# A change to a kernel

A Trainium2 kernel in raw Bass. Each change is traced through the code before it is run; then its result is given, and at the end why.

## The inputs

From the reference program:

~~~python
D_MODEL = 1024
BATCH = 1
SEQ = 256
DEPTH = 2
CONV_DIM = 512
CONV_WIDTH = 3
RET_HEADS = 4
RET_HEAD_DIM = 128
RET_DIM = RET_HEADS * RET_HEAD_DIM
GLA_HEADS = 4
GLA_KEY_HEAD_DIM = 64
GLA_VAL_HEAD_DIM = 128
GLA_KEY_DIM = GLA_HEADS * GLA_KEY_HEAD_DIM
GLA_VAL_DIM = GLA_HEADS * GLA_VAL_HEAD_DIM
GLA_GATE_RANK = 16
GLA_GATE_TAU = 16.0
N_BRANCHES = 3
CHUNK = 64
D_FF = (((8 * D_MODEL + 2) // 3 + 255) // 256) * 256
ROPE_BASE = 10000.0
EPS = 1e-6
IN_COLS = 3 * CONV_DIM + 4 * RET_DIM + 2 * GLA_KEY_DIM + 2 * GLA_VAL_DIM + GLA_GATE_RANK + N_BRANCHES * D_MODEL
GRID_W = 64
CTX_LEN = 256
CONV_K = 31
MLSTM_HEADS = 4
MLSTM_DIM = 1024
MLSTM_HEAD_DIM = MLSTM_DIM // MLSTM_HEADS
MLSTM_CHUNK = 64
M_INIT = -1e30
ATTN_HEADS = 8
ATTN_KV_HEADS = 2
ATTN_GROUP = ATTN_HEADS // ATTN_KV_HEADS
ATTN_HEAD_DIM = 64
ATTN_DIM = ATTN_HEADS * ATTN_HEAD_DIM
KV_DIM = ATTN_KV_HEADS * ATTN_HEAD_DIM
Q_BLOCK = 128
ROPE_THETA = 10000.0
D_FF_2 = 2816
FFN_CONV_K = 3
N_BRANCH = 3
def setup_inputs(seed=0):
    out = dict(first_inputs(seed))
    for name, value in second_inputs(seed + 1).items():
        if name != "x":
            out[name + "_2"] = value
    return out
def setup_inputs(seed=0):
    import zlib
    import numpy as np
    out = dict(_drawn_inputs(seed))
    spreads = {}
    factors = {'ada_b_2': 4.141,
     'norm1_w_2': 8.0,
     'norm2_w_2': 8.0,
     'branch_gate_b_2': 8.0,
     'conv_dw_b_2': 8.0,
     'conv_ln_w_2': 8.0,
     'conv_ln_b_2': 8.0,
     'mlstm_norm_w_2': 8.0,
     'q_norm_w_2': 8.0,
     'k_norm_w_2': 8.0,
     'ffn_conv_b_2': 8.0}
    for name, (base, spread) in spreads.items():
        noise = np.random.default_rng([zlib.crc32(name.encode()), seed]).standard_normal(out[name].shape)
        drawn = base * np.exp(spread * noise) if base else spread * noise
        out[name] = jnp.asarray(drawn.astype(out[name].dtype))
    for name, factor in factors.items():
        out[name] = (out[name] * factor).astype(out[name].dtype)
    return out
~~~

## The kernel

This version passes the check below. Parts that the changes do not touch are left out, as marked.

~~~python
import numpy as np
import concourse.bass as bass
from concourse import mybir
from concourse.alu_op_type import AluOpType as ALU
F32 = mybir.dt.float32
F32R = mybir.dt.float32r
I32 = mybir.dt.int32
ACT = mybir.ActivationFunctionType
AX_X = mybir.AxisListType.X
P = 128
D = 1024
KD = D // P
SEQ = 256
T2 = 2 * SEQ
X_PIECES = 4
CTX, LAT = (0, SEQ), (SEQ, T2)
DEPTH = 2
# ... lines 18 to 23 left out
FF = 2816
NFF = FF // P
# ... lines 26 to 35 left out
UNIT = 8
RAW, SPLIT = 3, 4
MODS = 6
ADA_LAYER = MODS * KD
ADA_UNITS = DEPTH * ADA_LAYER
ADA_SLOTS = 6
ADA_COLS = D // 4
GATES = list(range(3 * KD))
POST1, MID1, PRE1 = 3 * KD, 3 * KD + 1, 3 * KD + 2
FFNS = list(range(3 * KD + 3, 3 * KD + 3 + NFF))
POST2, MID2, PRE2 = FFNS[-1] + 1, FFNS[-1] + 2, FFNS[-1] + 3
N_PLACES = PRE2 + 1
def spread(n, places):
    out = [0] * N_PLACES
    for i in range(n):
        out[places[i * len(places) // n]] += 1
# ... lines 52 to 60 stand in the diff
        counts[MID2] += 4
        counts[PRE2] += 2
    assert sum(counts) == ADA_LAYER
    at, n = [], l * ADA_LAYER
    for more in counts:
        at.append(list(range(n, n + more)))
        n += more
# ... lines 68 to 88 left out
    def put(name, array, layer, cols, rows=None):
        out.append(Tile(name, array, layer, full if rows is None else rows, cols))
# ... lines 91 to 239 left out
    def put(block):
        nonlocal n
        blocks[n // UNIT, :, n % UNIT, :block.shape[1]] = block
        n += 1
# ... lines 244 to 262 left out
    def put(name, n):
        nonlocal at
        out[name] = (at, n)
        at += n
# ... lines 267 to 307 left out
        elif name in ("q_norm_w_2", "k_norm_w_2"):
# ... lines 309 to 360 left out
class Expect:
    def __init__(self, engine):
        self.engine, self.seen = engine, {}
    def need(self, sem, more=1):
        self.seen[sem.name] = self.seen.get(sem.name, 0) + more
        self.engine.wait_ge(sem, self.seen[sem.name])
    def later(self, sem, more):
        self.seen[sem.name] = self.seen.get(sem.name, 0) + more
        return self.seen[sem.name]
class Chain:
    def __init__(self, engine, sem):
        self.engine, self.sem, self.n = engine, sem, 0
    def do(self, instruction):
        instruction.then_inc(self.sem, 1)
        self.n += 1
        return self.n
    def settle(self, n=None):
        self.engine.wait_ge(self.sem, self.n if n is None else n)
# ... lines 379 to 383 left out
        self.bank, self.before, last_out = [], [], {}
# ... lines 385 to 417 left out
PLACE = Place()
# ... lines 419 to 442 left out
def mixer_stack_kernel(nc, stream, vectors, consts, decay, gla_masks, positions, x_in, ctx_in, out):
    names = set()
    class Region:
        def __init__(self, start, size):
            self.at, self.end = start, start + size
        def put(self, name, shape, dtype=F32):
            size = 4 * int(np.prod(shape[1:]))
            size += -size % 32
            assert self.at + size <= self.end, (name, self.at + size - self.end)
            assert name not in names
            names.add(name)
            t = nc.alloc_sbuf_tensor_at(name, shape, dtype, offset=self.at)
            self.at += size
            return t
        def view(self):
            return Region(self.at, self.end - self.at)
        def part(self, size):
            self.at += size
            assert self.at <= self.end
            return Region(self.at - size, size)
# ... lines 463 to 471 left out
    w_hi = sbuf.put("w_hi", [P, SPLIT, UNIT * P], F32R)
    w_lo = sbuf.put("w_lo", [P, SPLIT, UNIT * P], F32R)
# ... lines 474 to 476 left out
    hl = sbuf.put("hl", [P, 2, KD, T2], F32R)
# ... lines 478 to 483 left out
    work = R0.view().put("work", [P, KD, T2])
    mix = R1.view().put("mix", [P, KD, T2])
# ... lines 486 to 496 left out
    zrow = e.put("zrow", [P, SEQ + 2])
    r = R0.view()
    rq_raw = r.put("rq_raw", [P, RH, 2, SEQ])
# ... lines 500 to 506 stand in the diff
    r = R1.view()
    g_acc = r.put("g_acc", [P, GH, 3, P])
# ... lines 509 to 521 left out
    ada_rows = zrow[:, 0:ADA_COLS]
    r = RY.view()
    y1 = r.put("y1", [P, 2, 12, SEQ], F32R)
# ... lines 525 to 531 left out
    hid = r.put("hid", [P, 2, NFF, SEQ], F32R)
# ... lines 533 to 584 left out
    def query_roots(j):
        return p_sb[:, 0, :] if j % 2 else sd[:, :]
    def gate_rows(b, f):
# ... lines 588 to 594 stand in the diff
    ada_loaded = [sem(f"ada_loaded{i}") for i in range(ADA_SLOTS)]
    ada_used = sem("ada_used")
    ada_rows_out = sem("ada_rows_out")
# ... lines 598 to 602 left out
    tile_done = sem("tile_done")
    tile_out = sem("tile_out")
    x_loaded = [sem(f"x_loaded{i}") for i in range(X_PIECES)]
    ctx_loaded, vec_loaded, ones_loaded, cst_loaded, tables_loaded, stored = [
        sem(n) for n in ("ctx_loaded", "vec_loaded", "ones_loaded", "cst_loaded", "tables_loaded", "stored")]
    trig_args, trig_done = [
        sem(n) for n in ("trig_args", "trig_done")]
    eps_ready, half_ready, silu_c_ready = [
        sem(n) for n in ("eps_ready", "half_ready", "silu_c_ready")]
    x_ready = sem("x_ready")
    sq_tile = sem("sq_tile")
    sq_ready, stat_ready, std_ready = [
        sem(n) for n in ("sq_ready", "stat_ready", "std_ready")]
    norm_rows, hi_done, h_ready = [
        sem(n) for n in ("norm_rows", "hi_done", "h_ready")]
    rot_done, qk_ready = [
        sem(n) for n in ("rot_done", "qk_ready")]
    score_done, ret_a_ready, ret_o_done, ret_o_out = [
        sem(n) for n in ("score_done", "ret_a_ready", "ret_o_done", "ret_o_out")]
    logit_done, logit_out, logit_ln = [
        sem(n) for n in ("logit_done", "logit_out", "logit_ln")]
    lev_diff, lev_exp, lev_rows, lev_done, lev_taken = [
        sem(n) for n in ("lev_diff", "lev_exp", "lev_rows", "lev_done", "lev_taken")]
    gla_o_done, gla_o_out = [
        sem(n) for n in ("gla_o_done", "gla_o_out")]
    conv_used = sem("conv_used")
    mean_done, centred = [
# ... lines 630 to 637 stand in the diff
        sem(n) for n in ("ff_rows", "ff_hi", "ff_ready")]
    cin_used, cy_ready, ln_rows = [
        sem(n) for n in ("cin_used", "cy_ready", "ln_rows")]
    aq_scaled, aq_rot, aq_ready = [
        sem(n) for n in ("aq_scaled", "aq_rot", "aq_ready")]
    av_turned, av_out = [
        sem(n) for n in ("av_turned", "av_out")]
    a_score, a_neg, a_exp, a_prob = [
        sem(n) for n in ("a_score", "a_neg", "a_exp", "a_prob")]
    a_turned, a_pt, a_o_done, a_o_hi, a_o_out = [
        sem(n) for n in ("a_turned", "a_pt", "a_o_done", "a_o_hi", "a_o_out")]
    mg_turned, pre_ready, lsg_ln, lsg_ready = [
        sem(n) for n in ("mg_turned", "pre_ready", "lsg_ln", "lsg_ready")]
    fsum_done, gcol_ready, rows_turned, rows_ready = [
        sem(n) for n in ("fsum_done", "gcol_ready", "rows_turned", "rows_ready")]
    m_score, m_score_out, mx_done = [
        sem(n) for n in ("m_score", "m_score_out", "mx_done")]
    w_arg, w_exp, w_ready, m_acc = [
        sem(n) for n in ("w_arg", "w_exp", "w_ready", "m_acc")]
    em_in, em_out, m_taken, head_done = [
        sem(n) for n in ("em_in", "em_out", "m_taken", "head_done")]
    merge2_used = sem("merge2_used")
    fc_mid, fc_rows, fc_gate = [
        sem(n) for n in ("fc_mid", "fc_rows", "fc_gate")]
    ff2_rows, ff2_hi, ff2_ready = [
        sem(n) for n in ("ff2_rows", "ff2_hi", "ff2_ready")]
    dve_chain, act_chain = [
        sem(n) for n in ("dve_chain", "act_chain")]
# ... lines 666 to 678 left out
    with nc.Block() as block:
        @block.sync
        def _(sp):
# ... lines 682 to 691 left out
            def load_modulation(unit):
                l, i, slot = unit // ADA_LAYER, unit % ADA_LAYER, unit % ADA_SLOTS
                if i >= ADA_SLOTS:
                    sp.wait_ge(ada_used, unit - ADA_SLOTS + 1)
                else:
                    sp.wait_ge(y_rows, 2 * RH * l + (RH if slot < ADA_SLOTS - 1 else 2 * RH))
                    sp.wait_ge(gla_o_out, GH * (l + 1))
                sp.dma_start(ada_raw[slot], stream[unit].rearrange("p (a n) -> p a n", n=SEQ))\
                    .then_inc(ada_loaded[slot], 16)
# ... lines 701 to 712 left out
            for k in range(KD):
                sp.wait_ge(tile_out, PLACE.first_out[len(TILES) - KD + k] + 1)
# ... lines 715 to 729 left out
        def _(pe):
            E = Expect(pe)
            at = {"tile": 0, "unit": -1, "stat": 0, "rows": 0}
            def wait_unit(u):
                if u > at["unit"]:
                    pe.wait_ge(lo_ready, u + 1)
                    at["unit"] = u
            def bank_of(n):
                if PLACE.before[n]:
                    pe.wait_ge(tile_out, PLACE.before[n])
                return banks[PLACE.bank[n]]
            def product(x, c0, c1, count=1, fresh=None, late=None, more=1):
                for i_tile in range(count):
                    t, n, b = TILES[at["tile"]], PLACE.first_out[at["tile"]], PLACE.first_block[at["tile"]]
                    acc = bank_of(n)[:, c0:c1]
                    for k in range(t.k):
                        wait_unit((b + k) // UNIT)
                        slot, i = (b + k) // UNIT % SPLIT, (b + k) % UNIT
                        wh, wl = w_hi[:, slot, i * P:(i + 1) * P], w_lo[:, slot, i * P:(i + 1) * P]
                        if late and late[1] == k:
                            E.need(late[0])
                        if fresh and i_tile == 0:
                            E.need(fresh, more)
                        nc.tensor.matmul(acc, wh, x[:, 0, k, c0:c1], start=k == 0, stop=False)
                        nc.tensor.matmul(acc, wh, x[:, 1, k, c0:c1], start=False, stop=False)
                        last = nc.tensor.matmul(acc, wl, x[:, 0, k, c0:c1], start=False, stop=k == t.k - 1)
                        if k == t.k - 1:
                            last.then_inc(tile_done, 1)
                        elif i == UNIT - 1:
                            last.then_inc(unit_used, 1)
                    at["tile"] += 1
            def product_halves(x, c0, c1, count=1, fresh=None, more=1):
# ... lines 762 to 782 stand in the diff
                    t, n, b = TILES[at["tile"]], PLACE.first_out[at["tile"]], PLACE.first_block[at["tile"]]
                    for i in range(PLACE.outs[at["tile"]]):
                        acc = bank_of(n + i)[:, 0:2 * P]
                        c = first + i * P
                        for k in range(t.k):
                            u, j = (b + 2 * k) // UNIT, (b + 2 * k) % UNIT
                            wait_unit(u)
                            wh, wl = w_hi[:, u % SPLIT, j * P:(j + 2) * P], w_lo[:, u % SPLIT, j * P:(j + 2) * P]
                            nc.tensor.matmul(acc, h_hi[:, k, c:c + P], wh, start=k == 0, stop=False)
                            nc.tensor.matmul(acc, h_hi[:, k, c:c + P], wl, start=False, stop=False)
                            last = nc.tensor.matmul(acc, h_lo[:, k, c:c + P], wh, start=False, stop=k == t.k - 1)
                        last.then_inc(tile_done, 1)
# ... lines 795 to 804 left out
            def last_rows_sum(c0, c1):
                row_sum(0, 2, work[:, 0, c0:c1], c0, c1)
                E.need(sq_tile, KD)
                nc.tensor.matmul(STAT[:, c0:c1], ones, work[:, KD - 1, c0:c1], start=False, stop=True)\
                    .then_inc(stat_ready, 1)
            def norm_sum(k, c0, c1):
                row_sum(k, KD, work[:, k, c0:c1], c0, c1)
            def norm_sums(c0, c1):
                for k in range(KD):
# ... lines 814 to 832 stand in the diff
                last.then_inc(ada_used, 1)
            def turn_modulation(part):
                pe.wait_ge(ada_rows_out, part + 1)
                pe.wait_ge(gla_o_out, GH * (part // MODS + 1))
                if part:
                    pe.wait_ge(mod_ready, part)
                for j in range(2):
                    last = nc.tensor.transpose(X[4][:, j * P:(j + 1) * P], ada_rows[:, j * P:(j + 1) * P], ident)
                last.then_inc(ada_turned, 1)
            def modulation_at(l, place):
# ... lines 843 to 848 left out
            for l in range(DEPTH):
# ... lines 850 to 854 left out
                for step, i in MIX1:
# ... lines 856 to 860 left out
                    elif step == "diag" or step == "take":
# ... lines 862 to 864 left out
                        else:
                            pe.wait_ge(tile_out, outs["g"])
                            if l:
                                turn_modulation(MODS * l - 1)
                        for h in range(GH):
# ... lines 870 to 872 left out
                            bank = X[1 + h % 2]
# ... lines 874 to 888 left out
                    elif step == "rot":
                        pe.wait_ge(tile_out, outs["r", i])
# ... lines 891 to 905 left out
                    elif step == "mix":
                        pe.wait_ge(tile_out, outs["rv"])
# ... lines 908 to 919 left out
                    elif step == "gout":
                        E.need(lev_taken)
                        pe.wait_ge(tile_out, outs["gv"])
# ... lines 923 to 931 left out
                        row_sum(0, 1, o_sq[:, i, :], 0, T2)
                    outs[step] = outs[step, i] = PLACE.first_out[at["tile"]]
                pe.wait_ge(centred, 2 * (l + 1))
# ... lines 935 to 946 stand in the diff
                norm_sums(c0, c1)
                modulation_at(l, PRE1)
# ... lines 949 to 955 stand in the diff
            for l in range(DEPTH):
                c0 = 0 if l < DEPTH - 1 else SEQ
                cols = slice(c0, T2)
# ... lines 959 to 962 left out
                for step, i in mixer2(l):
                    if step in ("c", "mq", "mo"):
                        product(hl, c0, T2, 2, fresh=h_ready if (step, i) == ("c", 0) else None)
# ... lines 966 to 989 left out
                    elif step == "vturn":
                        pe.wait_ge(tile_out, outs["v", 0])
# ... lines 992 to 994 left out
                    elif step == "gturn":
                        pe.wait_ge(tile_out, outs["mg", 0])
# ... lines 997 to 1062 left out
                    elif step == "mscore":
# ... lines 1064 to 1068 left out
                        pe.wait_ge(tile_out, outs["mk", i])
# ... lines 1070 to 1088 left out
                    elif step == "acc":
                        h, d, n = i
                        n_head = l * MH + h
                        if n == 0 and d == 0:
                            pe.wait_ge(tile_out, outs["mv", h])
# ... lines 1094 to 1098 left out
                        for j in range(3):
                            acc = X[3] if j == 0 else X[j - 1]
# ... lines 1101 to 1120 left out
        def _(act):
# ... lines 1122 to 1124 left out
            def split_through(u):
                while at["unit"] <= min(u, N_UNITS - 1):
                    n = at["unit"]
                    act.wait_ge(raw_loaded[n % RAW], 16 * (n // RAW + 1))
                    if n >= SPLIT:
                        kind, count = PLACE.free[n - SPLIT]
                        act.wait_ge(tile_done if kind == "tile" else unit_used, count)
                    nc.scalar.activation(w_hi[:, n % SPLIT, :], raw[:, n % RAW, :], ACT.Copy).then_inc(hi_ready, 1)
                    at["unit"] += 1
            def next_tile():
                i = at["tile"]
                first, t = PLACE.first_block[i], TILES[i]
                last = (first + t.k * t.wide - 1) // UNIT
                split_through(first // UNIT + SPLIT - 1 if t.wide == 2 else last + SPLIT - 1)
                at["tile"] += 1
                return PLACE.first_out[i]
            def take(dst, c0, c1, func=ACT.Copy, scale=1.0, bias=0.0):
                n = next_tile()
                E.need(tile_done)
                src = banks[PLACE.bank[n]][:dst.shape[0], c0:c1]
                if len(dst.shape) == 3:
                    src = src.rearrange("p (s n) -> p s n", n=SEQ)
                nc.scalar.activation(dst, src, func, bias=bias, scale=scale).then_inc(tile_out, 1)
            def take_values(dst, v):
                n = next_tile()
                for i in range(PLACE.outs[at["tile"] - 1]):
                    E.need(tile_done)
                    nc.scalar.activation(dst[:, i, v * 2 * P:(v + 1) * 2 * P], banks[PLACE.bank[n + i]][:, 0:2 * P],
                                         ACT.Copy).then_inc(tile_out, 1)
            def square(k, src, c0, c1, done):
                nc.scalar.activation(work[:, k, c0:c1], src[:, k, c0:c1], ACT.Square).then_inc(done, 1)
# ... lines 1156 to 1167 left out
            def split_norm(c0, c1):
                for k in range(KD):
                    E.need(norm_rows)
                    nc.scalar.activation(h_hi[:, k, c0:c1], work[:, k, c0:c1], ACT.Copy).then_inc(hi_done, 1)
            def split_shifted(n, l, c0):
                for k in range(KD):
                    E.need(norm_rows)
                    for i in range(c0 // SEQ, 2):
                        part = slice(i * SEQ, (i + 1) * SEQ)
                        last = nc.scalar.activation(h_hi[:, k, part], work[:, k, part], ACT.Identity,
                                                    bias=mod[:, l, 3 * n * KD + k, i:i + 1])
# ... lines 1179 to 1189 stand in the diff
                act.wait_ge(tile_out, n + 1)
                nc.scalar.activation(rows, rows, func, scale=scale).then_inc(done, 1)
            def square_update(c0, c1, next_norm):
                outs = []
                for f in range(KD + 1):
                    if f < KD:
                        outs.append(next_tile())
                        E.later(tile_done, 1)
                    if next_norm and f:
                        act.wait_ge(tile_out, outs[f - 1] + 1)
# ... lines 1200 to 1202 left out
            for l in range(DEPTH):
# ... lines 1204 to 1207 left out
                def split_y(b, rows):
                    E.need(y_rows)
                    nc.scalar.activation(y1_hi[:, b, :], rows, ACT.Copy).then_inc(y_hi_done, 1)
                def square_heads(o, i):
                    nc.scalar.activation(o_sq[:, i, :], o[:, 2 * i:2 * i + 2, :], ACT.Square).then_inc(sq_ready, 1)
                for step, i in MIX1:
# ... lines 1214 to 1262 left out
                    elif step == "mix":
                        E.need(ret_o_done)
                        nc.scalar.activation(o_ret[:, i, :], X[4][:, 0:SEQ], ACT.Copy).then_inc(ret_o_out, 1)
                    elif step == "gout":
                        for h in range(GH):
                            E.need(gla_o_done)
                            nc.scalar.activation(o_gla[:, h, :], X[4][:, 0:SEQ], ACT.Copy).then_inc(gla_o_out, 1)
# ... lines 1270 to 1275 left out
                            split_y(4 + 2 * i + j, o_ret[:, 2 * i + j, :])
                def merged(f):
                    E.need(merged_rows)
# ... lines 1279 to 1287 stand in the diff
                            for j in range(2, RH):
                                split_y(4 + j, o_ret[:, j, :])
                            square_heads(o_gla, 0)
# ... lines 1291 to 1303 left out
                for t in range(NFF + 1):
# ... lines 1305 to 1308 left out
                    if t:
                        E.need(ff_rows)
                        nc.scalar.activation(hid_hi[:, t - 1, :], half_sum, ACT.Copy).then_inc(ff_hi, 1)
# ... lines 1312 to 1316 left out
            for l in range(DEPTH):
# ... lines 1318 to 1325 left out
                for step, i in mixer2(l):
# ... lines 1327 to 1363 left out
                    elif step == "qsq":
                        a = c0 if i < AG else 0
                        act.wait_ge(tile_out, outs["q", i] if i < AG else outs["k", 0])
                        nc.scalar.activation(query_squares(i)[:, a:T2], aq[:, i, a:T2], ACT.Square).then_inc(sq_ready, 1)
# ... lines 1368 to 1382 left out
                    elif step == "att":
# ... lines 1384 to 1389 left out
                        if 1 <= i <= len(steps):
# ... lines 1391 to 1394 left out
                            nc.scalar.activation(pt_sb[:, b, 0:keys], X[2 + b][:, 0:keys], ACT.Copy).then_inc(a_pt, 1)
# ... lines 1396 to 1413 left out
                    elif (step, i) == ("ln", 3):
                        C.settle()
                        for t in range(4):
                            nc.scalar.activation(y2_hi[:, t, cols], cy[:, t, cols], ACT.Copy).then_inc(y_hi_done, 1)
                    elif step == "mscore":
                        for t in range(4):
                            E.need(m_score)
                            nc.scalar.activation(s_sb[:, t, cols], X[t % 2][:, cols], ACT.Copy).then_inc(m_score_out, 1)
                    elif step == "em":
# ... lines 1423 to 1426 left out
                        nc.scalar.activation(em[:, cols], X[4][:, cols], ACT.Exp, scale=-1.0).then_inc(em_out, 1)
                    elif step == "warg":
# ... lines 1429 to 1432 left out
                        nc.scalar.activation(w, w, ACT.Exp, scale=-1.0).then_inc(w_exp, 1)
                    elif step == "hsq":
                        E.need(head_done)
                        for j in range(2):
                            nc.scalar.activation(s_sb[:, j, cols], hacc[:, j, cols], ACT.Square).then_inc(sq_ready, 1)
# ... lines 1438 to 1444 left out
                act.wait_ge(tile_done, outs["gate", (2, KD - 1)])
                for f in range(KD):
                    E.need(merged_rows)
                    nc.scalar.activation(h_hi[:, f, cols], mix[:, f, cols], ACT.Copy).then_inc(merged_hi, 1)
# ... lines 1449 to 1451 left out
                for half in range(2):
                    n0 = NFF * l + FF_HALF * half
                    gate_rows2 = []
                    for t in range(FF_HALF + 2):
                        if t < FF_HALF:
                            if t >= 2:
                                act.wait_ge(ff2_rows, n0 + t - 1)
                            for j in range(2):
# ... lines 1460 to 1466 left out
                                nc.scalar.activation(fc[:, t % 2, j, cols], rows, ACT.Identity,
                                                     bias=v_("ffn_conv_b_2", l, i),
                                                     scale=v_("ffn_conv_w_2", l, 2 * NFF + i)).then_inc(fc_mid, 1)
# ... lines 1470 to 1480 left out
        def _(dve):
# ... lines 1482 to 1484 left out
            MUL, ADD, SUB = ALU.mult, ALU.add, ALU.subtract
# ... lines 1486 to 1500 left out
            def add_square(k, c0, c1):
                E.need(sq_tile)
                if k > 1:
                    C.settle(added[0])
                if k:
                    last = V.tensor_tensor(work[:, 0, c0:c1], work[:, 0, c0:c1], work[:, k, c0:c1], ADD)
                    if k < KD - 2:
                        added[0] = C.do(last)
                    else:
                        last.then_inc(sq_ready, 1)
            added = {}
            def both_halves(acc):
                return acc[:, :].rearrange("p (s n) -> p n s", n=SEQ)
            def add_halves(dst):
                n = E.later(tile_out, 1) - 1
                dve.wait_ge(tile_done, n + 1)
                V.reduce_sum(dst, both_halves(banks[PLACE.bank[n]]), AX_X).then_inc(tile_out, 1)
# ... lines 1518 to 1527 stand in the diff
                dve.wait_ge(tile_out, E.seen[tile_out.name])
                written = []
                for k in range(KD + 1):
                    if k < KD:
                        written.append(C.do(V.scalar_tensor_tensor(work[:, k, c0:c1], mix[:, k, c0:c1], v_(name, l, k),
                                                                   sd[:, c0:c1], MUL, MUL)))
                    if k:
                        C.settle(written[k - 1])
                        V.tensor_tensor(xs[:, k - 1, c0:c1], xs[:, k - 1, c0:c1], work[:, k - 1, c0:c1], ADD)\
                            .then_inc(x_ready, 1)
            V.memset(eps[:, :], EPS).then_inc(eps_ready, 1)
            def rotation_angles():
# ... lines 1540 to 1546 left out
                for dst, quarter in ((ang2, 0.25), (ang, 0.0)):
# ... lines 1548 to 1552 left out
                    for part in TURN:
                        C.do(V.scalar_tensor_tensor(dst[:, :], turns[:, :], -float(part), src[:, :], MUL, ADD))
                        C.settle()
                        src = dst
                    if quarter:
                        C.do(V.tensor_scalar(dst[:, :], dst[:, :], float(np.pi / 2), None, ADD))
                        C.settle()
                    last = V.tensor_scalar(dst[:, :], dst[:, :], 3.1415925, -3.1415925, ALU.min, ALU.max)
                    if quarter:
                        C.do(last)
# ... lines 1563 to 1569 stand in the diff
                turned = X[4][:, 0:2 * P].rearrange("p (c j r) -> p j c r", c=2, j=4)[:, :, :, 0:2]
                bias = v_("ada_b_2", l, i, KD).rearrange("p (j c) -> p j c", c=2).unsqueeze(3).to_broadcast([P, 4, 2, 2])
                V.tensor_tensor(mod[:, l, i:i + KD, :].rearrange("p (j c) s -> p j c s", c=2), turned, bias, ADD)\
                    .then_inc(mod_ready, 1)
            def modulation_at(l, place):
                if (l, place) in MOD_AT:
                    add_modulation(MOD_AT[l, place])
                if (l, place) in ROWS_AT:
                    take_modulation(ROWS_AT[l, place])
# ... lines 1579 to 1582 left out
            for l in range(DEPTH):
# ... lines 1584 to 1607 left out
                for step, i in MIX1:
# ... lines 1609 to 1627 left out
                    elif step == "rot":
                        dve.wait_ge(tile_out, outs["r", i])
# ... lines 1630 to 1638 left out
                        V.tensor_tensor(rqk[:, i, :, :], rqk[:, i, :, :], rq_raw[:, i, :, :], ADD).then_inc(qk_ready, 1)
# ... lines 1640 to 1677 left out
                    elif step == "conv":
                        if i == 0:
                            C.do(V.memset(zrow[:, 0:2], 0.0))
                        dve.wait_ge(tile_out, outs["c", i])
# ... lines 1682 to 1699 left out
                    elif step == "mean":
                        for j in range(2):
                            E.need(mean_done)
                            two = o_ret[:, 2 * j:2 * j + 2, :]
                            V.scalar_tensor_tensor(two, X[3 * j][:, :].rearrange("p (a n) -> p a n", a=2), -1.0 / RD, two,
                                                   MUL, ADD).then_inc(centred, 1)
                        due = E.seen[mean_done.name]
                        dve.wait_ge(centred, due)
                    elif step == "norm":
                        dve.wait_ge(tile_out, outs["rg"])
                        head_norm(o_ret, i, "ret_gn_w")
                    elif step == "split":
                        head_low(o_ret, i, 4)
                def merged_low(f):
# ... lines 1714 to 1731 stand in the diff
                                head_norm(o_gla, f // 2, "gla_gn_w")
                            elif f in (2, 4):
                                head_low(o_gla, f // 2 - 1, 8)
                        else:
                            C.do(V.scalar_tensor_tensor(half_sum, g, 1.0, half_sum, ADD, MUL))
# ... lines 1737 to 1743 stand in the diff
                                    merged_low(f - 1)
                        modulation_at(l, KD * b + f)
                merged_low(KD - 1)
# ... lines 1747 to 1749 left out
                for t in range(NFF + 1):
                    if t < NFF:
                        add_halves(ff_g[:, t % 2, :])
                    if t:
                        dve.wait_ge(ff_hi, NFF * l + t)
                        V.tensor_tensor(hid_lo[:, t - 1, :], half_sum, hid_hi[:, t - 1, :], SUB).then_inc(ff_ready, 1)
                    if t < NFF:
                        if t:
                            dve.wait_ge(ff_ready, NFF * l + t)
                        dve.wait_ge(tile_out, add_halves(half_sum))
                        E.need(ffg_ready)
                        V.tensor_tensor(half_sum, ff_g[:, t % 2, :], half_sum, MUL).then_inc(ff_rows, 1)
# ... lines 1762 to 1764 left out
            def norm2(n, l, c0):
                inverse_root(c0, T2)
                streams = [(i, slice(i * SEQ, (i + 1) * SEQ)) for i in range(c0 // SEQ, 2)]
                for k in range(KD + 2):
# ... lines 1769 to 1773 left out
                    if k >= 2:
                        E.need(hi_done)
                        for i, part in streams:
                            last = V.scalar_tensor_tensor(h_lo[:, k - 2, part], work[:, k - 2, part],
                                                          mod[:, l, 3 * n * KD + k - 2, i:i + 1], h_hi[:, k - 2, part],
                                                          ADD, SUB)
                        last.then_inc(h_ready, 1)
            def add_gated(part_of_mod, l, c0, first_tile, next_norm):
                for f in range(KD):
# ... lines 1783 to 1795 stand in the diff
                    if next_norm and f >= 2:
                        add_square(f - 2, c0, T2)
                if next_norm:
                    add_square(KD - 2, c0, T2)
                    E.later(sq_tile, 1)
                dve.wait_ge(tile_out, n + 1)
# ... lines 1802 to 1811 left out
            for l in range(DEPTH):
# ... lines 1813 to 1829 left out
                for step, i in mixer2(l):
                    if step in COUNT:
                        outs[step, i] = E.later(tile_out, COUNT[step])
                    elif step == "glu":
                        for j in range(2):
                            dve.wait_ge(tile_out, outs["c", i + j])
                            V.scalar_tensor_tensor(z2[:, j, first:2, PAD:PAD + SEQ], by_stream(cin[:, j, 1, cols]), 1.0,
                                                   by_stream(cin[:, j, 0, cols]), ADD, MUL).then_inc(cin_used, 1)
# ... lines 1838 to 1862 left out
                    elif step == "qrot":
# ... lines 1864 to 1870 left out
                        V.tensor_tensor(x, x, turned, ADD).then_inc(aq_ready, 1)
# ... lines 1872 to 1945 left out
                    elif step == "merge":
                        b, f = i
                        dve.wait_ge(tile_out, outs["branch", i])
                        g, y = gate_rows(b, f)[:, cols], branch_sb[:, f % 2, cols]
                        if b == 0:
                            V.scalar_tensor_tensor(mix[:, f, cols], g, 1.0, y, ADD, MUL).then_inc(merge2_used, 1)
# ... lines 1952 to 1955 left out
                        V.tensor_tensor(mix[:, f, cols], mix[:, f, cols], y, ADD).then_inc(merge2_used, 1)
                        if b == 2:
                            dve.wait_ge(merge2_used, KD * (3 * l + b) + f + 1)
                            dve.sem_inc(merged_rows, 1)
# ... lines 1960 to 2008 left out
                    elif step == "hout":
                        dve.wait_ge(tile_out, outs["mo", i])
# ... lines 2011 to 2026 left out
                for f in range(KD):
                    E.need(merged_hi)
                    V.tensor_tensor(h_lo[:, f, cols], mix[:, f, cols], h_hi[:, f, cols], SUB).then_inc(merged_ready, 1)
# ... lines 2030 to 2032 left out
                for half in range(2):
                    first_tile = FFN2_AT[l] + half * (2 * FF_HALF + KD)
                    gate_rows2 = []
                    for t in range(FF_HALF + 2):
                        if t < FF_HALF:
                            b = t % 2
                            for j in range(2):
# ... lines 2040 to 2042 left out
                                else:
                                    rows = banks[SUMS_G[t % len(SUMS_G)] if j else SUM_A][:, 0:SEQ]
                                    n = E.later(tile_out, 1) - 1
                                    dve.wait_ge(tile_done, n + 1)
                                    C.do(V.reduce_sum(rows, both_halves(banks[PLACE.bank[n]]), AX_X))
                                    C.settle()
                                    dve.sem_inc(sum_ready, 1)
                                    dve.sem_inc(tile_out, 1)
# ... lines 2051 to 2066 left out
                        if t >= 2:
                            E.need(ff2_hi)
                            last = V.tensor_tensor(hid2_lo[:, t - 2, cols], gate_rows2[t - 2], hid2_hi[:, t - 2, cols], SUB)
                            if l < DEPTH - 1:
                                last.then_inc(tile_out, 2)
# ... lines 2072 to 2098 left out
~~~

## The check

Each version is built for the chip and then run in the instruction-level simulator with its race detector on. The run must end, and the outputs must be finite and agree with the reference within bounds. A version can fail by a data race, a semaphore race, a deadlock, NaN or inf, wrong values, a read of memory that it has not written, or a refusal by the build. The simulator fills memory that was never written with NaN and refuses most reads of bytes that still belong to an earlier tile. The race detector takes semaphore waits and drains, with what follows from them, as order. Queue order serves between TensorE's matmuls and transposes, except in the row-tile case below; on another engine it does not order a compute instruction's write after an earlier compute instruction's read, whatever the distance. It also counts as data races, when nothing orders them, two engines on one PSUM bank and 32-partition quadrant, reads included; two matmuls from different row tiles of one tiling mode into one bank and quadrant; and two Pool instructions in which different Q7 cores both read or both write the same 16 partitions, the cores being counted from each operand's start partition. A wait on an engine's compute instruction covers its earlier compute instructions. Most reads of SBUF or PSUM bytes last written under another tensor's name are refused, padding included.

## Change 1, to the kernel above

~~~diff
--- before.py
+++ after.py
@@ -52,9 +52,9 @@
     return out
 def ada_places(l):
     counts = spread(14 if l < DEPTH - 1 else 17, GATES[2:])
-    for place, n in ((POST1, 2), (MID1, 4), (PRE1, 4 if l < DEPTH - 1 else 5)):
+    for place, n in ((POST1, 2), (MID1, 4), (PRE1, 5)):
         counts[place] += n
-    for place, n in enumerate(spread(16 if l < DEPTH - 1 else 20, FFNS[:NFF - 4])):
+    for place, n in enumerate(spread(15 if l < DEPTH - 1 else 20, FFNS[:NFF - 4])):
         counts[place] += n
     if l < DEPTH - 1:
         counts[POST2] += 2
@@ -500,7 +500,8 @@
     rqk = r.put("rqk", [P, RH, 2, SEQ])
     r = R0.view()
     gate1 = r.put("gate1", [P, 2, SEQ])
-    r.part(6 * 1024)
+    branch1 = r.put("branch1", [P, 2, SEQ])
+    r.part(4 * 1024)
     o_sq = r.put("o_sq", [P, 2, 2 * SEQ])
     r = R0.view()
     ff_g = r.put("ff_g", [P, 2, SEQ])
@@ -588,7 +589,7 @@
         return wgt[:, f, :] if b == 0 and f < EARLY else gate_sb[:, f % 2, :]
     banks = [nc.alloc_psum_tensor(f"bank{i}", [P, T2], F32) for i in range(8)]
     STAT, X = banks[2], banks[3:8]
-    half_sum = X[3][:, 0:SEQ]
+    half_sum = STAT[:, 0:SEQ]
     def sem(name):
         return nc.alloc_semaphore(name)
     raw_loaded = [sem(f"raw_loaded{i}") for i in range(RAW)]
@@ -630,8 +631,8 @@
         sem(n) for n in ("mean_done", "centred")]
     y_rows, y_hi_done, y_ready = [
         sem(n) for n in ("y_rows", "y_hi_done", "y_ready")]
-    sum_ready, gate1_ready, ffg_ready = [
-        sem(n) for n in ("sum_ready", "gate1_ready", "ffg_ready")]
+    merge_used, sum_ready, gate1_ready, ffg_ready = [
+        sem(n) for n in ("merge_used", "sum_ready", "gate1_ready", "ffg_ready")]
     merged_rows, merged_hi, merged_ready = [
         sem(n) for n in ("merged_rows", "merged_hi", "merged_ready")]
     ff_rows, ff_hi, ff_ready = [
@@ -762,21 +763,29 @@
                 for i_tile in range(count):
                     t, n, b = TILES[at["tile"]], PLACE.first_out[at["tile"]], PLACE.first_block[at["tile"]]
                     acc = bank_of(n)
-                    for k in range(t.k):
-                        wait_unit((b + k) // UNIT)
-                        slot, i = (b + k) // UNIT % SPLIT, (b + k) % UNIT
-                        wh, wl = w_hi[:, slot, i * P:(i + 1) * P], w_lo[:, slot, i * P:(i + 1) * P]
+                    def high(k):
+                        w = w_hi[:, (b + k) // UNIT % SPLIT, (b + k) % UNIT * P:((b + k) % UNIT + 1) * P]
+                        return nc.tensor.matmul(acc[:, :], w, x[:, :, k, c0:c1], start=k == 0, stop=k == t.k - 1)
+                    def low(k):
+                        w = w_lo[:, (b + k) // UNIT % SPLIT, (b + k) % UNIT * P:((b + k) % UNIT + 1) * P]
+                        return nc.tensor.matmul(acc[:, 0:SEQ], w, x[:, 0, k, c0:c1], start=False, stop=False)
+                    k0 = 0
+                    while k0 < t.k:
+                        wait_unit((b + k0) // UNIT)
+                        k1 = min(t.k, k0 + (1 if fresh and i_tile == 0 else UNIT - (b + k0) % UNIT))
                         if fresh and i_tile == 0:
                             E.need(fresh, more)
-                        if k:
-                            nc.tensor.matmul(acc[:, 0:SEQ], wl, x[:, 0, k, c0:c1], start=False, stop=False)
-                        last = nc.tensor.matmul(acc[:, :], wh, x[:, :, k, c0:c1], start=k == 0, stop=k == t.k - 1)
-                        if not k:
-                            last = nc.tensor.matmul(acc[:, 0:SEQ], wl, x[:, 0, k, c0:c1], start=False, stop=False)
-                        if k == t.k - 1:
+                        if k0 == 0:
+                            high(0)
+                        for k in range(k0, k1):
+                            last = low(k)
+                        for k in range(max(k0, 1), k1):
+                            last = high(k)
+                        if k1 == t.k:
                             last.then_inc(tile_done, 1)
-                        elif i == UNIT - 1:
+                        elif (b + k1) % UNIT == 0:
                             last.then_inc(unit_used, 1)
+                        k0 = k1
                     at["tile"] += 1
             def values(first, count=1):
                 for _ in range(count):
@@ -814,19 +823,20 @@
                     norm_sum(k, c0, c1)
             def projected(x, l, c0, fresh, next_norm, more=1):
                 if l == DEPTH - 1:
-                    product_halves(x, c0, T2, KD, fresh=fresh, more=more)
+                    product_halves(x, c0, T2, KD - 1, fresh=fresh, more=more)
+                    product(x, c0, T2)
                 else:
                     product(x, c0, T2, KD, fresh=fresh, more=more)
                 if next_norm:
                     last_rows_sum(c0, T2)
             def modulation_unit(unit):
                 part, k, slot = unit // KD, unit % KD, unit % ADA_SLOTS
-                acc = X[1 + part % 2]
+                acc = X[1 + part % 3]
                 pe.wait_ge(ada_loaded[slot], 16 * (unit // ADA_SLOTS + 1))
                 if unit == 0:
                     pe.wait_ge(silu_c_ready, 1)
-                if k == 0 and part >= 2:
-                    pe.wait_ge(ada_rows_out, part - 1)
+                if k == 0 and part >= 3:
+                    pe.wait_ge(ada_rows_out, part - 2)
                 for j in range(4):
                     last = nc.tensor.matmul(acc[32 * j:32 * j + 2, 0:ADA_COLS], silu_c[:, k, :], ada_raw[slot][:, j, :],
                                             start=k == 0, stop=k == KD - 1)
@@ -935,12 +945,14 @@
                 for b in range(3):
                     E.need(y_ready)
                     for f in range(KD):
-                        product_halves(hl, c0, c1)
-                        product_halves(y1[:, :, 4 * b:4 * b + 4, :], 0, SEQ)
+                        multiply = product_halves if b else product
+                        multiply(hl, c0, c1)
+                        multiply(y1[:, :, 4 * b:4 * b + 4, :], 0, SEQ)
                         if b == 0 and f in (1, 3):
                             row_sum(0, 1, o_sq[:, f // 2, :], 0, T2)
                         modulation_at(l, KD * b + f)
-                product_halves(y1, 0, SEQ, KD, fresh=merged_ready)
+                product_halves(y1, 0, SEQ, KD - 1, fresh=merged_ready)
+                product(y1, 0, SEQ)
                 modulation_at(l, POST1)
                 last_rows_sum(c0, c1)
                 modulation_at(l, MID1)
@@ -949,7 +961,8 @@
                 for t in range(NFF):
                     product_halves(hl, c0, c1, 2, fresh=None if t else h_ready)
                     modulation_at(l, FFNS[t])
-                product_halves(hid, 0, SEQ, KD, fresh=ff_ready)
+                product_halves(hid, 0, SEQ, KD - 1, fresh=ff_ready)
+                product(hid, 0, SEQ)
                 modulation_at(l, POST2)
                 last_rows_sum(c0, c1)
                 modulation_at(l, MID2)
@@ -1179,11 +1192,16 @@
                     last.then_inc(hi_done, 1)
             def square_rows():
                 c0, c1 = LAT
-                for f in range(KD):
+                for f in range(KD - 1):
                     n = next_tile()
                     E.later(tile_done, 1)
                     act.wait_ge(tile_out, n + 1)
                     square(f, mix, c0, c1, sq_tile)
+                n = next_tile()
+                E.need(tile_done)
+                last = banks[PLACE.bank[n]][:, 0:SEQ]
+                nc.scalar.activation(work[:, KD - 1, c0:c1], last, ACT.Square).then_inc(sq_tile, 1)
+                nc.scalar.activation(mix[:, KD - 1, c0:c1], last, ACT.Copy).then_inc(tile_out, 1)
             def on_sum(rows, func, scale, done):
                 n = next_tile()
                 E.later(tile_done, 1)
@@ -1279,9 +1297,15 @@
                     nc.scalar.activation(y1_hi[:, f, :], mix[:, f, c0:c1], ACT.Copy, scale=0.5).then_inc(merged_hi, 1)
                 for b in range(3):
                     for f in range(KD):
-                        on_sum(gate1[:, f % 2, :], ACT.Tanh, 0.5, gate1_ready)
-                        next_tile()
-                        E.later(tile_done, 1)
+                        if b:
+                            on_sum(gate1[:, f % 2, :], ACT.Tanh, 0.5, gate1_ready)
+                            next_tile()
+                            E.later(tile_done, 1)
+                        else:
+                            if f >= 2:
+                                act.wait_ge(merge_used, KD * l + f - 1)
+                            take(gate1[:, f % 2, :], c0, c1, ACT.Tanh, scale=0.5)
+                            take(branch1[:, f % 2, :], 0, SEQ)
                         if b == 2 and f:
                             merged(f - 1)
                         if b == 0 and f == 0:
@@ -1518,10 +1542,12 @@
                 return n + 1
             def add_normed(name, l):
                 c0, c1 = LAT
-                for f in range(KD):
+                for f in range(KD - 1):
                     add_halves(mix[:, f, c0:c1])
                     if f >= 2:
                         add_square(f - 2, c0, c1)
+                E.later(tile_out, 1)
+                add_square(KD - 3, c0, c1)
                 add_square(KD - 2, c0, c1)
                 E.later(sq_tile, 1)
                 inverse_root(c0, c1)
@@ -1563,7 +1589,7 @@
                 last.then_inc(trig_args, 1)
             def take_modulation(part):
                 dve.wait_ge(ada_used, KD * (part + 1))
-                V.tensor_copy(ada_rows, X[1 + part % 2][:, 0:ADA_COLS]).then_inc(ada_rows_out, 1)
+                V.tensor_copy(ada_rows, X[1 + part % 3][:, 0:ADA_COLS]).then_inc(ada_rows_out, 1)
             def add_modulation(part):
                 l, i = part // MODS, part % MODS * KD
                 dve.wait_ge(ada_turned, part + 1)
@@ -1714,18 +1740,22 @@
                     E.need(merged_hi)
                     V.scalar_tensor_tensor(y1_lo[:, f, :], mix[:, f, SEQ:T2], 0.5, y1_hi[:, f, :], MUL, SUB)\
                         .then_inc(merged_ready, 1)
-                mixed = {}
                 for b in range(3):
                     for f in range(KD):
                         g = gate1[:, f % 2, :]
-                        add_halves(g)
-                        C.settle()
-                        if b == 2 and f:
-                            dve.wait_ge(merged_rows, KD * l + f)
-                        dve.wait_ge(tile_out, add_halves(half_sum))
-                        E.need(gate1_ready)
+                        if b:
+                            if (b, f) == (1, 0):
+                                dve.wait_ge(merge_used, KD * (l + 1))
+                            add_halves(g)
+                            C.settle()
+                            if b == 2 and f:
+                                dve.wait_ge(merged_rows, KD * l + f)
+                            dve.wait_ge(tile_out, add_halves(half_sum))
+                            E.need(gate1_ready)
                         if b == 0:
-                            mixed[f] = C.do(V.scalar_tensor_tensor(mix[:, f, SEQ:T2], g, 1.0, half_sum, ADD, MUL))
+                            E.need(tile_out, 2)
+                            V.scalar_tensor_tensor(mix[:, f, SEQ:T2], g, 1.0, branch1[:, f % 2, :], ADD, MUL)\
+                                .then_inc(merge_used, 1)
                             if f == 0:
                                 head_low(o_ret, 1, 4)
                             if f in (1, 3):
@@ -1737,7 +1767,7 @@
                             C.settle()
                             last = V.tensor_tensor(mix[:, f, SEQ:T2], mix[:, f, SEQ:T2], half_sum, ADD)
                             if b == 1:
-                                mixed[f] = C.do(last)
+                                C.do(last)
                             else:
                                 last.then_inc(merged_rows, 1)
                                 if f:
@@ -1783,13 +1813,15 @@
                     n = PLACE.first_out[first_tile + f]
                     E.later(tile_out, 1)
                     dve.wait_ge(tile_done, n + 1)
-                    for i in range(2):
+                    for i in range(1 if l == DEPTH - 1 and f == KD - 1 else 2):
                         acc = slice(i * SEQ, (i + 1) * SEQ)
+                        if l == DEPTH - 1 and f == KD - 1:
+                            acc = slice(SEQ, T2)
                         stream = i if l < DEPTH - 1 else 1
                         part = slice(stream * SEQ, (stream + 1) * SEQ)
                         last = V.scalar_tensor_tensor(xs[:, f, part], banks[PLACE.bank[n]][:, acc],
                                                       mod[:, l, part_of_mod * KD + f, stream:stream + 1], xs[:, f, part], MUL, ADD)
-                        if l == DEPTH - 1 and i == 0:
+                        if l == DEPTH - 1 and i == 0 and f < KD - 1:
                             C.do(last)
                             C.settle()
                     last.then_inc(tile_out, 1)
~~~

### Trace

**Step 1. The diff in order.**
- `ada_places`: PRE1 becomes 5 for both layers; the layer 0 FFN spread drops to 15.
- SBUF: `branch1` [P,2,SEQ] follows `gate1` in R0; the skip shrinks to 4 KiB.
- PSUM: `half_sum` moves from `X[3]` to `STAT[:, 0:SEQ]`.
- Semaphore `merge_used` is added.
- `product_halves` is regrouped per unit.
- `projected`, in the last layer, ends with a plain `product`.
- Modulation accumulators rotate over `X[1..3]`, with the wait on `ada_rows_out` at `part - 2`.
- PE uses plain `product` for branch 0 of the merge, and for the last tile of both first-block projections.
- ACT: `square_rows` takes the last tile itself; the b=0 merge uses `take`.
- DVE: `add_normed`, `take_modulation`, the merge loop and `add_gated` follow suit.

**Step 2. Modulation counts.** `assert sum(counts) == ADA_LAYER` wants 6*8 = 48. Layer 0: 14+2+4+5+15 = 40, plus POST2 2, MID2 4, PRE2 2, gives 48. Layer 1: 17+2+4+5+20 = 48. The assertion holds.

**Step 3. R0 layout.** `gate1` is 2*256*4 = 2048 bytes, `branch1` another 2048, the skip 4096, so `o_sq` still starts at 8192. The name `branch1` is new. ACT's `take(branch1[:, f % 2, :], 0, SEQ)` writes all 256 columns of a slot before DVE reads it. The bytes were under `rq_raw` and `work[:, 1]`. ACT writes only after `E.need(tile_done)` for a merge tile. PE issued that tile after the qk and y waits, so DVE's rotation reads and PE's reads are behind it. Other tensors in the omitted layout lines cannot be checked.

**Step 4. Regrouped `product_halves`.** Take b%8 = 0, k=8, no fresh: k0=0, k1=8; `high(0)` starts all 512 columns, `low(0..7)` add to 0:256, `high(1..7)` follow, stop on 7, and `tile_done` rides on `high(7)`. With b%8 = 6, k=22: groups are 0..1, 2..9, 10..17, 18..21. Each of the first three ends where (b+k1)%8 = 0 and increments `unit_used` once, as before. Each group lies in one unit, and that unit was awaited. With fresh, k1 = k0+1, so `E.need` runs once per k. In group 0 the last instruction is `low(0)`, issued after `high(0)`. Matmuls complete in program order, so the increment covers both. No low precedes `high(0)`, so the start flag clears nothing useful.

**Step 5. Column halves of the new plain tiles.** Gate tile at b=0: `product(hl, 256, 512)` writes bank columns 256:512, and `take(gate1..., c0, c1, ...)` reads 256:512. Branch tile: columns 0:256 written, 0:256 read. Projections `product(y1, 0, SEQ)` and `product(hid, 0, SEQ)` write 0:256; `square_rows` reads `[:, 0:SEQ]`. Last-layer `projected`: `product(x, c0, T2)` with c0=256 writes 256:512, and `add_gated` for f=7 sets `acc = slice(SEQ, T2)` with one trip, stream 1. The plain product sums hi*hi, hi*lo and lo*hi, the same terms as the halves.

**Step 6. Branch 0 handshake.** ACT f=0,1 has no wait. For f=2 it waits `merge_used >= 8l+1`, which says DVE consumed f=0 in slot 0. For f=7 it waits 8l+6, meaning f=5 consumed. DVE does `E.need(tile_out, 2)` per f, matching two ACT increments. `merge_used` has only DVE increments, eight per layer. Could it deadlock with the head norms? DVE increments `merge_used` for f=1 before its head norm there, and ACT's take at f=3 asks for only two. PE's bank waits depend on ACT takes, whose `merge_used` waits need only those. No cycle shows in the printed lines.

**Step 7. Branch 0 to branch 1.** At (1,0) DVE waits `merge_used >= 8(l+1)`, closing its own writes of `mix` and reads of `gate1` before `add_halves(g)` rewrites slot 0. ACT's writes are covered by the `tile_out` need at f=7, which also orders ACT's increments ahead of DVE's. `gate1_ready` is incremented and awaited only for b≥1, 16 each side. `mixed` has no remaining reader.

**Step 8. `half_sum` in STAT.** Who else touches that bank?
- b=0: PE's `row_sum` at f=1,3, with ACT and DVE finishing the root. `half_sum` is not used there any more. DVE's `head_norm(o_gla, 1)` comes before b=1, and depends on the root.
- b=1,2: only DVE; the next overwrite follows `C.settle()` or the `merged_rows` wait.
- After b=2: the last read leads to `merged_rows`, `merged_hi`, `merged_ready`, which PE needs before the projection, hence before `last_rows_sum`.
- FFN: norm sums end in the inverse root and `h_ready` before the first FFN tile. ACT copies `half_sum` for `ff_hi`; DVE waits for it, then `ff_ready` before the next write. PE needs `ff_ready` for every k before any STAT sum.

The bank rule of the Trainium skill's PSUM page (two engines, same bank and quadrant) is met by these waits. Columns 0:256 are rewritten by start matmuls later, so old bits do not matter.

**Step 9. Three accumulators.** Part 3 reuses `X[1]` and waits `ada_rows_out >= 1`, so part 0 was copied. Part 5 reuses `X[3]` after count 3, so part 2 was copied. PE and DVE both use `1 + part % 3`. `X[3]` was `half_sum` during the merge and FFN and is now free of it. Part 5 (layer 0's last) now lies in `X[3]` instead of `X[2]`. Could layer 1 overwrite it before the copy? `turn_modulation(5)` waits `ada_rows_out >= 6` ahead of the level work. The `X[3]` use by the mean step comes after DVE work of layer 1. DVE's copy is earlier in its queue, and a wait on a DVE compute instruction covers earlier compute ones. Whether PLACE or a score step uses `X[3]` before that is in omitted lines. Part 11 is likewise in `X[3]`, and its turn waits for the copy.

**Step 10. The last projection tile.** ACT f=6 waits `tile_out` n+1, so DVE's increment is in before ACT's for f=7. ACT's `E.need(tile_done)` follows `E.later` for seven, so it waits for tile 8. It squares into `work[:, 7]` and copies into `mix[:, 7]`. Earlier DVE reads of `mix[:, 7]` lie before `merged_ready` or `h_ready`, both awaited by PE. DVE adds squares 0..4 in the loop, then `KD - 3` = 5 and `KD - 2` = 6; PE adds 7 after `sq_tile`. DVE then waits `tile_out >= E.seen`, including the `E.later(tile_out, 1)`, before reading `mix`. Later DVE increments follow that wait.

**Step 11. `add_gated` order.** For f=7 the only trip writes `xs[:, 7, 256:512]`; no second half accumulates, so dropping `C.do`/`C.settle` loses nothing. `last.then_inc(tile_out, 1)` still frees the bank. Operands stay one PSUM tensor plus SBUF, fp32.

**Step 12. Weighing.** No printed line gives a fault. The riskiest new access is the modulation accumulator in `X[3]` carried across layers, closed as far as shown by the `ada_rows_out` waits; next is DVE's `half_sum` in STAT, closed by `merged_ready` and `ff_ready`. The remaining risk is a bank conflict with an unprinted user of `X[3]`. The forecast is a pass.

Verdict before the run: it passes the check (chance of passing: 80 in 100).

### Result

The version passed the check. It also gave the right result on a Trainium2 chip.

## Why change 1 passed

A near version failed with a data race:

~~~text
RaceCondition: Single-core race (core 0)
WRITE(gate1_76) without proper synchronization with prior op READ(gate1_76) which is DVE instruction #163, but this WRITE is only synchronized with DVE instructions through #162.
Prior Instruction I-23572 : DVE TensorScalarPtr wait:S[tile_out]>=55 out=[dt.float32@mix_62_set+3328:[[4096, 128], [1, 256]]] in=[dt.float32@gate1_76_set:[[512, 128], [1, 256]], 1, dt.float32@branch1_77_set:[[512, 128], [1, 256]]] op0=AluOpType.add reverse0=False op1=AluOpType.mult reverse1=False apply_transpose=False is_tensor_scalar_addr=False is_scalar_tensor_tensor=True is_tensor_tensor_scan=False negate_second_output=False  update:S[merge_used]++1
[cut]
~~~

From that version to this one:

~~~diff
--- before.py
+++ after.py
@@ -1745,4 +1745,6 @@
                         g = gate1[:, f % 2, :]
                         if b:
+                            if (b, f) == (1, 0):
+                                dve.wait_ge(merge_used, KD * (l + 1))
                             add_halves(g)
                             C.settle()
@@ -1764,6 +1766,4 @@
                             C.do(V.scalar_tensor_tensor(half_sum, g, 1.0, half_sum, ADD, MUL))
                             C.settle()
-                            if b == 1:
-                                dve.wait_ge(merge_used, KD * l + f + 1)
                             last = V.tensor_tensor(mix[:, f, SEQ:T2], mix[:, f, SEQ:T2], half_sum, ADD)
                             if b == 1:
~~~

The easiest break is the hand-over from branch 0 to branch 1 on the Vector queue. Branch 0 reads `gate1[:, f % 2, :]` and signals only `merge_used`, with no `C.do`. Branch 1 opens with `add_halves(g)`, a Vector write into slot 0. The check's text gives the rule: off TensorE, queue order does not order a compute instruction's write after an earlier compute instruction's read.

`dve.wait_ge(merge_used, KD * (l + 1))` at (1, 0) asks for all 8 signals of the layer before that write.

The near version waited for `KD * l + f + 1` only ahead of the `mix` addition, after the write. Its message fits: the prior read stores to `mix` at 3328 = 6 * 512 + 256, so f = 6, and reads `gate1` slot 0. The write is likely the `reduce_sum` of (1, 0), since the message does not print it. Cover through #162 likely came from ACT's f = 7 wait, `KD * l + f - 1`, 6 in layer 0, which reaches f = 5; f = 6 is #163.

Inside branch 0, ACT rewrites a slot only after `act.wait_ge(merge_used, KD * l + f - 1)`, the signal of f - 2.

The trace in hindsight. The forecast was right. Step 7 decided it: it places `merge_used >= 8(l+1)` before `add_halves(g)` rewrites slot 0, exactly the pair in the near run. Step 6 closes ACT's side.

Recounted: 48 units in each layer, `o_sq` at 8192, the groups 2 + 8 + 8 + 4 = 22, ACT's f = 7 wait of 8l+6, and accumulator reuse at counts 1 and 3.

Step 12 ranked `X[3]` above this hand-over, though the near run failed at the hand-over. Step 9 left `X[3]` users and PLACE in unprinted lines, and step 3 left other R0 tensors there; the pass settles both doubts for the simulator, and the chip run gave the right result.

To carry over. When one branch of a Vector loop signals its reads on a new semaphore instead of the chain, check that a wait or an explicit drain covers the shared slot's last read before the next branch's first write into it, not merely before a later use.
